# A change to a kernel

A Trainium2 kernel in raw Bass. Each change is traced through the code before it is run; then its result is given, and at the end why.

## The inputs

From the reference program:

~~~python
D_MODEL = 1024
BATCH = 1
SEQ = 256
DEPTH = 2
FOURIER_WIDTH = D_MODEL // 2
FOURIER_GROUPS = 4
CONV_WIDTH = D_MODEL // 2
CONV_KERNEL = 31
HEAD_DIM = 64
N_Q_HEADS = D_MODEL // HEAD_DIM
N_KV_HEADS = N_Q_HEADS // 4
WINDOW = 128
BLOCK = 128
ROPE_THETA = 10000.0
N_EXPERTS = 16
EXPERT_FF = D_MODEL
CAPACITY_FACTOR = 2
EPS = 1e-6
N_EVEN = (DEPTH + 1) // 2
N_ODD = DEPTH // 2
F32 = jnp.float32
DEPTH_2 = 1
GRID_W = 64
CTX_LEN = 256
N_MIX_GROUPS = 4
D_GROUP = D_MODEL // N_MIX_GROUPS
D_MIX = N_MIX_GROUPS * D_GROUP
A_HEADS = 4
A_QK = 32
A_V = D_GROUP // A_HEADS
Q_BLOCK = 128
ROPE_BASE = 10000.0
B_HEADS = 4
B_DIM = D_GROUP // B_HEADS
WIN_R = 8
WIN_C = 16
POOL_SIZES = (2, 4, 8, 16)
POOL_CH = D_GROUP // len(POOL_SIZES)
HY_CH = D_GROUP
HY_ORDER = 2
HY_SHORT = 3
HY_BANDS = 16
HY_EMB = 1 + 2 * HY_BANDS
HY_HIDDEN = 64
HY_SIN_FREQ = 1.0
HY_MIN_DECAY = math.log(1e-2) / 1.5
HY_MAX_DECAY = math.log(1e-2) / 0.3
N_EXPERT_GROUPS = 4
TOPK_GROUPS = 1
TOP_K = 2
def setup_inputs(seed=0):
    out = dict(first_inputs(seed))
    for name, value in second_inputs(seed + 1).items():
        if name != "x":
            out[name + "_2"] = value
    return out
def setup_inputs(seed=0):
    import zlib
    import numpy as np
    out = dict(_drawn_inputs(seed))
    spreads = {}
    factors = {'mix_norm_g': 8.0,
     'ffn_norm_g': 3.786,
     'conv_b': 3.47,
     'conv_ln_g': 8.0,
     'conv_ln_b': 8.0,
     'attn_sink': 8.0,
     'router_b': 8.0,
     'b_rpb_2': 34.04,
     'a_lambda_2': 3.678,
     'pool_scale_2': 2.865}
    for name, (base, spread) in spreads.items():
        noise = np.random.default_rng([zlib.crc32(name.encode()), seed]).standard_normal(out[name].shape)
        drawn = base * np.exp(spread * noise) if base else spread * noise
        out[name] = jnp.asarray(drawn.astype(out[name].dtype))
    for name, factor in factors.items():
        out[name] = (out[name] * factor).astype(out[name].dtype)
    return out
~~~

## The kernel

This version passes the check below. Parts that the changes do not touch are left out, as marked.

~~~python
import math
from contextlib import ExitStack
import numpy as np
import concourse.bass as bass
from concourse import mybir
F32 = mybir.dt.float32
I32 = mybir.dt.int32
U32 = mybir.dt.uint32
ALU = mybir.AluOpType
ACT = mybir.ActivationFunctionType
X = mybir.AxisListType.X
P = 128
D = 1024
KD = D // P
SEQ = 256
NT = SEQ // P
# ... lines 17 to 19 left out
PAD = TAPS // 2
GROUPS = HALF // P
E = 16
CAP = 2 * SEQ // E
ROOM = 64
# ... lines 25 to 54 left out
GATE_ROW = {0: 1, 2: 2, 4: 3, 5: 4}
def shape_constants():
# ... lines 57 to 63 left out
    wide = np.zeros((P, 2, 2, P))
# ... lines 65 to 127 left out
def build(nc, A, WHERE):
    with ExitStack() as ctx:
        def sb(name, shape, dt=F32):
            return ctx.enter_context(nc.sbuf_tensor(name, shape, dt))
        sems, made = {}, {}
        def S(name):
            if name not in sems:
                sems[name] = ctx.enter_context(nc.semaphore(name))
            return sems[name]
        def then(eng, ins, name):
            made[name] = made.get(name, 0) + 1
            ins.then_inc(S(name), 1)
            eng.wait_ge(S(name), made[name])
# ... lines 141 to 146 left out
        ps = ctx.enter_context(nc.psum_tensor("ps", [P, 8, 512], F32))
        ring = sb("ring", [P, SLOTS, PIECE])
        x = sb("x", [P, NT, D])
        xn = sb("xn", [P, NT, D])
        hT = sb("hT", [P, KD, SEQ])
        tmp = sb("tmp", [P, NT, D])
        gate = sb("gate", [P, D])
# ... lines 154 to 156 left out
        last_gain = sb("last_gain", [P, D])
# ... lines 158 to 160 left out
        gate_rows = sb("gate_rows", [P, 6, 512])
# ... lines 162 to 195 left out
        wide = C("wide").rearrange("p (c n m) -> p c n m", c=2, n=2)
# ... lines 197 to 200 left out
        ss, inv, rstd, root = small[:, 0:2], small[:, 2:4], small[:, 4:6], small[:, 6:8]
# ... lines 202 to 208 left out
        def place_free(sp, n, more=0):
# ... lines 210 to 261 left out
        ye = experts_area(SEQ)
# ... lines 263 to 377 left out
        ye3 = routed_area(512)
        spread3 = routed_area(SEQ)
        dense_area = Area()
        acc = dense_area(NT, D)
# ... lines 382 to 688 left out
                then(dve, v.tensor_scalar(fa[0:64, :], ps[0:64, 6, 0:SEQ], b, None, ALU.add), "filter_out")
# ... lines 690 to 702 left out
                then(dve, v.tensor_scalar(fnorm, ps[:, 6, :], EPS, None, ALU.add), "filter_out")
# ... lines 704 to 750 left out
        def pool_block2(pool, load_gate_bias):
            pool.wait_ge(S("x_ready"), 8)
            pool.dma_start(gate_rows[:, 0:4, :].rearrange("p a f -> p (a f)"), A["dft"]).then_inc(S("b2_const"), 16)
# ... lines 754 to 756 left out
            pool.wait_ge(S("x_ready"), 10)
            pool.dma_start(last_gain[:, :], A["final_g"].broadcast_to([P, D])).then_inc(S("last_gain"), 16)
# ... lines 759 to 769 left out
            pool.dma_start(xn[:, :, :].rearrange("p a b -> p (a b)"), A["pool_m"]).then_inc(S("pool_m"), 16)
            pool.wait_ge(S("scores2_ps"), N2)
            load_gate_bias_now(pool)
            pool.wait_ge(S("x_ready"), 12)
            pool.dma_start(gate[:, :], A["ada_b_2"][0, 5 * D:6 * D].rearrange("(a f) -> a f", a=1)
                           .broadcast_to([P, D])).then_inc(S("gate_bias"), 16)
        def load_gate_bias_now(pool):
            pool.dma_start(gate[:, :], A["ada_b_2"][0, 2 * D:3 * D].rearrange("(a f) -> a f", a=1)
                           .broadcast_to([P, D])).then_inc(S("gate_bias"), 16)
# ... lines 779 to 783 left out
        def in_a_done(eng, T):
            if T == 0:
                eng.wait_ge(S("in_ps"), 1)
            else:
                eng.wait_ge(S("piece_used"), P_IN2 + 4)
        def pT2_count(g):
            return g + 1 if g < 8 else 8 + 2 * (g - 7)
        def pe_block2(pe, mm, tr, transposed_norm, h_ready, gate_row):
# ... lines 792 to 804 left out
            pe.wait_ge(S("gate_added"), 4)
# ... lines 806 to 812 left out
            for T in range(NT):
                for q in range(4):
                    for kk in range(2):
# ... lines 816 to 819 left out
                        if T == 1 and kk == 1:
                            last.then_inc(S("piece_used"), 1)
# ... lines 822 to 839 left out
            def pool_in(bank):
                for T in range(NT):
                    for k in range(KD):
                        last = mm(ps[:, bank, SEQ * T:SEQ * T + SEQ], hT[:, k, P * T:P * T + P],
                                  wide_in(4 + k // 2)[:, k % 2, 512:768], k + T == 0, k == KD - 1)
                        if T == 1 and k % 2 and k < KD - 1:
                            last.then_inc(S("piece_used"), 1)
# ... lines 847 to 854 left out
            def long_conv(o, step):
# ... lines 856 to 873 left out
                else:
                    pe.wait_ge(S("y_spec"), o + 1)
                    for c in range(2):
                        for kt in range(2):
                            first = mm(ps[:, 7, SEQ * c:SEQ * c + SEQ], yspec[:, 0, kt, P * c:P * c + P], ivc[:, kt, :],
                                       c + kt == 0, False)
                            if o == 0 and (c, kt) in ((0, 0), (0, 1), (1, 0)):
                                first.then_inc(S("piece_used"), 1)
# ... lines 882 to 884 left out
            def out_part(T, i):
# ... lines 886 to 892 left out
                if T == 1:
                    last.then_inc(S("piece_used"), 1)
# ... lines 895 to 931 left out
            def x_turned(T, banks):
                pe.wait_ge(S("x_ready"), 11 + T)
# ... lines 934 to 958 left out
            for g in range(N2 + 1):
# ... lines 960 to 1010 left out
                if g == 11:
                    pe.wait_ge(S("ycat2_ready"), 1)
                    mm(ps[:, 7, :], wide[:, 1, 1, :], gate_rows[:, 4, :], True, True).then_inc(S("gate_ps"), 1)
# ... lines 1014 to 1065 left out
            pe.wait_ge(S("xn_act"), 8)
# ... lines 1067 to 1082 left out
        def pe_dense(pe, mm, tr, h_ready):
            pe.wait_ge(S("gate_ready"), GATE_ROW[5])
# ... lines 1085 to 1091 left out
            with pe.Fori(0, E // 4) as i:
                for u in range(4):
                    n = P_MOE_C + 6 * u
                    for s in range(2):
                        for q in range(2):
# ... lines 1097 to 1105 left out
                            last.then_inc(S("piece_used"), 1)
                    pe.wait_ge(S("hid2_ready"), u + 1 + 4 * i)
                    for q in range(2):
# ... lines 1109 to 1116 left out
                        last.then_inc(S("piece_used"), 1)
# ... lines 1118 to 1120 left out
        def pe_routed(pe, mm, tr):
            def gather(c, k, out):
                n = ROOM * len(chunk_experts(c))
                for T in range(NT):
                    last = mm(out[:, 0:n], xn[:, T, P * k:P * k + P], onehot3[:, c % 2, T, 0:n],
                              k % 2 == 0 and T == 0, T == NT - 1)
                return last
            def scatter(e):
                pe.wait_ge(S("ye3_ready"), e + 1)
                for T in range(NT):
                    for c in range(2):
# ... lines 1132 to 1138 stand in the diff
                n = P_MOE_C + 6 * e
                c, u = e // CHUNK, e % CHUNK
                for s in range(2):
# ... lines 1142 to 1147 left out
                    for q in range(2):
# ... lines 1149 to 1156 left out
                        last.then_inc(S("piece_used"), 1)
# ... lines 1158 to 1160 left out
                if e == 1:
                    pe.wait_ge(S("gate_ready"), GATE_ROW[5])
# ... lines 1163 to 1183 left out
                if e:
                    pe.wait_ge(S("ye3_ready"), e)
                for q in range(2):
# ... lines 1187 to 1193 left out
                    last.then_inc(S("piece_used"), 1)
            pe.wait_ge(S("spread3_ready"), E + 1)
            scatter(E)
        def act_block2(sc_, act_, norm, hT_out, table_for):
# ... lines 1198 to 1200 left out
            for half in range(2):
                sc_.wait_ge(S("ctx_ps"), half + 1)
# ... lines 1203 to 1205 left out
            for T in range(NT):
                in_a_done(sc_, T)
                act_(pla[:, T, :], ps[:, 2 * T + 1, :], ACT.Copy).then_inc(S("in_a_act"), 1)
            def turned_out(n, bank, out):
                sc_.wait_ge(S("qk_ps"), n)
                o = out.rearrange("p a b -> p (a b)") if len(out.shape) == 3 else out
                act_(o, ps[:, bank, :], ACT.Copy).then_inc(S("qk_ready"), 1)
            def vt_out(o):
                sc_.wait_ge(S("lc_ps"), 3 * o + 1)
                act_(vt.rearrange("p t c -> p (t c)"), ps[:, 7, :], ACT.Copy).then_inc(S("vt_ready"), 1)
            turned_out(1, 4, qTa)
            turned_out(2, 5, kTa[:, 0])
# ... lines 1218 to 1229 stand in the diff
                act_(hT[:, 4:8, P * T:P * T + P], ps[:, bank, :].rearrange("p (j s) -> p j s", j=4), ACT.Copy)\
                    .then_inc(S("hT_act"), 1)
            def exponentials(T):
# ... lines 1233 to 1235 left out
            def scaled(T):
                sc_.wait_ge(S("rstd"), 7 + T)
                act_(in_order(xn[:, T, :]), dealt(x[:, T, :]), ACT.Copy, scale=rstd[:, T:T + 1])\
                    .then_inc(S("xn_act"), 1)
            for g in range(N2 + 1):
# ... lines 1241 to 1248 left out
                if g in (2, 3):
                    sc_.wait_ge(S("in_b_ps"), g - 1)
                    act_(plb[:, g - 2, :], ps[:, 5 if g == 2 else 7, :], ACT.Copy).then_inc(S("in_b_act"), 1)
# ... lines 1252 to 1258 left out
                if g == 9:
                    sc_.wait_ge(S("aside_arg"), 8)
                    act_(oa_root, oa_s, ACT.Sqrt).then_inc(S("aside_done"), 1)
# ... lines 1262 to 1280 left out
                if g:
                    sc_.wait_ge(S("o2_ps"), g)
                    if kind == "diff":
                        act_(oa[:, T, h, :], ps[:, 6, SEQ * par:SEQ * par + HD], ACT.Copy).then_inc(S("o2_ready"), 1)
# ... lines 1285 to 1288 left out
            squared(1)
            x_turned(1, 1)
            rooted(1)
            table_for(ACT.Exp)
# ... lines 1293 to 1296 left out
            sc_.wait_ge(S("fits_ready"), 1)
            count = sc_.value_load(most_i[0:1, :], min_val=0, max_val=SEQ)
            with sc_.If(count <= ROOM):
# ... lines 1300 to 1306 stand in the diff
                     ACT.Identity, scale=gain[:, 5, k:k + 1], bias=mod[:, 15, k % 4, k // 4, 1:2])\
                    .then_inc(S("xs_act"), 1)
        def act_dense(sc_, act_, hT_out):
            hT_out(6, 5, 5, 1, 0)
            with sc_.Fori(0, E // 4) as i:
                for u in range(4):
                    sc_.wait_ge(S("piece_used"), P_MOE_C + 6 * u + 2 + BODY * i)
                    act_(act2, ps[:, 0:2, :].rearrange("p b s -> p (b s)"), ACT.Silu).then_inc(S("act2_ready"), 1)
                    sc_.wait_ge(S("hid2_ready"), u + 1 + 4 * i)
        def act_routed(sc_, act_):
            for e in range(E + 1):
                n = P_MOE_C + 6 * e
                sc_.wait_ge(S("piece_used"), n + 2)
# ... lines 1320 to 1322 left out
                sc_.wait_ge(S("hidT3_ps"), e + 1)
                act_(hidT3.rearrange("p b h s -> p (b h s)"), ps[:, 5, SEQ:2 * SEQ], ACT.Copy)\
                    .then_inc(S("hidT3_ready"), 1)
# ... lines 1326 to 1334 stand in the diff
            dve.wait_ge(S("xn_dve"), 5)
            for T in range(NT):
                then(dve, v.tensor_tensor(x[:, T, :], xn[:, T, :], last_gain[:, :], ALU.mult),
                     "x_ready")
            norm(5)
            hT_out(4, 4, SITE5, 1, 0)
# ... lines 1341 to 1478 left out
            dve.wait_ge(S("gate_bias"), 16 * 5)
            dve.wait_ge(S("gate_ps"), GATE_ROW[4])
            link(v.tensor_tensor(gate[:, 0:512], ps[:, 5, :], gate[:, 0:512], ALU.add))
            then(dve, v.tensor_tensor(gate[:, 512:1024], ps[:, 7, :], gate[:, 512:1024], ALU.add), "gate_ready")
            router(2, 5, 1)
            link(v.memset(gsum, NEG))
            link(v.tensor_scalar(base, C("iota")[:, 0:E], float(ROOM), 1.0, ALU.mult, ALU.add))
            link(v.tensor_scalar(beyond, C("iota")[:, 0:E], -float(ROOM), float(ROOM * (MORE - 1)), ALU.mult, ALU.add))
            def x_turned(T, bank):
# ... lines 1488 to 1498 stand in the diff
                dve.wait_ge(S("logits_ps"), 5 + T)
                if T == 0:
                    link(v.tensor_copy(shift_logit, ps[:, bank, E:2 * E]))
                link(v.scalar_tensor_tensor(sco[:, T], ps[:, bank, 0:E], rstd[:, t], shift_logit,
# ... lines 1503 to 1540 left out
            dve.wait_ge(S("piece_used"), P_OUT2 + 4)
# ... lines 1542 to 1554 left out
            v.tensor_scalar(over, rank, float(ROOM), None, ALU.is_ge)
            for T in range(NT):
                link(v.max(spots[:, T, :], place[:, T, :]))
            onehot_part(v, link, 0, 0, 2 * ROOM)
# ... lines 1559 to 1563 left out
            link(v.tensor_scalar(most[:, 0:1], best[:, 0:1], float(ROOM), None, ALU.subtract))
            link(v.tensor_tensor(most[:, 0:1], most[:, 0:1], best[:, 1:2], ALU.max))
            link(v.tensor_copy(most_i, most[:, 0:1]))
# ... lines 1567 to 1593 stand in the diff
            for T in range(NT):
                link(v.tensor_scalar(onehot3[:, c % 2, T, o], C("iota")[:, o], here[:, T, 0:1], None, ALU.is_equal))
            for T in range(NT):
                ins = v.scalar_tensor_tensor(onehot3[:, c % 2, T, o], C("iota")[:, o], here[:, T, 1:2],
                                             onehot3[:, c % 2, T, o], op0=ALU.is_equal, op1=ALU.add)
                if T == 0:
                    link(ins)
            made["onehot3_ready"] = made.get("onehot3_ready", 0) + 1
            ins.then_inc(S("onehot3_ready"), 1)
# ... lines 1603 to 1608 left out
        def dve_dense(dve, v):
            then(dve, v.memset(acc, 0.0), "routed_chain")
            with dve.Fori(0, E // 4) as i:
                for u in range(4):
                    dve.wait_ge(S("piece_used"), P_MOE_C + 6 * u + 4 + BODY * i)
# ... lines 1614 to 1617 left out
                    dve.wait_ge(S("piece_used"), P_MOE_C + 6 * u + 6 + BODY * i)
# ... lines 1619 to 1624 left out
        def dve_routed(dve, v):
            def link(ins):
                then(dve, ins, "routed_chain")
            def build(c):
                n = ROOM * len(chunk_experts(c))
                onehot_part(v, link, c, 0 if c else 2 * ROOM, n)
# ... lines 1631 to 1633 left out
                for T in range(NT):
                    g = gates[:, T, es[0]:es[0] + len(es)] if es[0] < E else more_gate[:, T, :]
                    link(v.tensor_tensor(onegate[:, c % 2, T, 0:len(es)],
# ... lines 1637 to 1642 stand in the diff
                c, u = e // CHUNK, e % CHUNK
                if u == 0 and c + 1 < CHUNKS:
                    build(c + 1)
                dve.wait_ge(S("piece_used"), n + 4)
# ... lines 1647 to 1653 left out
                if c + 1 < CHUNKS:
                    w = ROOM * len(chunk_experts(c + 1))
                    dve.wait_ge(S("gather2_ps"), 4 + e + 1)
                    for k in (2 * u, 2 * u + 1):
# ... lines 1658 to 1664 stand in the diff
            def stream(n, src):
                if n >= SLOTS:
                    place_free(sp, n)
                load(sp, n, src)
# ... lines 1669 to 1693 left out
            sp.dma_start(x[:, :, :], A["x"].rearrange("(t p) f -> p t f", p=P)).then_inc(S("x_loaded"), 16)
            sp.dma_start(const[:, :], A["const"]).then_inc(S("const"), 16)
# ... lines 1696 to 1710 left out
            def experts(n0, layer):
                with sp.Fori(0, E // 2) as i:
                    for u in range(2):
# ... lines 1714 to 1723 left out
                        for kp in range(4):
                            n = n0 + 12 * u + 8 + kp
                            place_free(sp, n, BODY * i)
                            load(sp, n, down[:, 0, kp])
# ... lines 1728 to 1734 left out
            for g in range(16, CBS):
                ada_pieces(g)
            experts(P_MOE_B, 1)
# ... lines 1738 to 1746 stand in the diff
            pool.wait_ge(S("piece_used"), P_ADA + 9)
            pool.dma_start(gate[:, :], A["ada_b"][0, 0, 2 * D:3 * D].rearrange("(a f) -> a f", a=1).broadcast_to([P, D]))\
                .then_inc(S("gate_bias"), 16)
# ... lines 1750 to 1752 left out
            pool.dma_start(rows[:, :], A["rows"].broadcast_to([P, rows.shape[1]])).then_inc(S("routers"), 16)
            pool.dma_start(last_gain[:, :], A["final_norm_g"].broadcast_to([P, D])).then_inc(S("last_gain"), 16)
            for h in range(NA_H):
                pool.dma_start(rpb_rows[h, :, :, 0:127],
                               A["rpb"][h, 4:11].unsqueeze(1).broadcast_to([7, 64, 127]))\
                    .then_inc(S("rpb_copied"), 16)
            ada_biases = [A["ada_b"][l, j] for l in range(2) for j in range(2)]
            gate_bias = [b[2 * D:3 * D] for b in ada_biases]
            gate_bias += [A["ada_b_2"][0, 2 * D:3 * D], A["ada_b_2"][0, 5 * D:6 * D]]
            def load_gate_bias(k):
                pool.wait_ge(S("x_ready"), 2 * k)
                pool.dma_start(gate[:, :], gate_bias[k].rearrange("(a f) -> a f", a=1).broadcast_to([P, D]))\
                    .then_inc(S("gate_bias"), 16)
            load_gate_bias(1)
            pool.wait_ge(S("squares"), 4)
# ... lines 1768 to 1776 left out
        def _(pe):
            def mm(out, lhsT, rhs, start, stop):
                return pe.matmul(out, lhsT, rhs, start=start, stop=stop, skip_group_check=True)
# ... lines 1780 to 1789 left out
            def ada_piece(g, kp):
                n = ada_at(g) + kp
                loaded(pe, n)
                if g < 2:
# ... lines 1794 to 1798 left out
                    last.then_inc(S("piece_used"), 1)
# ... lines 1800 to 1806 left out
                last.then_inc(S("piece_used"), 1)
# ... lines 1808 to 1814 left out
            def adaln():
# ... lines 1816 to 1823 left out
                pe.wait_ge(S("xn_act"), 1)
                pe.wait_ge(S("xn_dve"), 1)
# ... lines 1826 to 1837 left out
            def transposed_norm(k, norms, bank0=4):
                pe.wait_ge(S("xn_act"), norms + 1)
                pe.wait_ge(S("xn_dve"), norms + 1)
# ... lines 1841 to 1850 left out
            def gate_row(site, cond, bank0=6):
                for n in range(2):
                    last = mm(ps[:, bank0 + n, :], wide[:, cond, n, :], gate_rows[:, site, :], True, True)
                last.then_inc(S("gate_ps"), 1)
            def project_out(n0, src):
                for kp in range(4):
# ... lines 1857 to 1864 left out
                    last.then_inc(S("piece_used"), 1)
            def fourier_conv():
                for kp in range(4):
# ... lines 1868 to 1879 left out
                    last.then_inc(S("piece_used"), 1)
# ... lines 1881 to 1884 left out
                for q in range(2):
# ... lines 1886 to 1892 left out
                    last.then_inc(S("piece_used"), 1)
# ... lines 1894 to 1918 left out
                def out_rows(kp, kk):
# ... lines 1920 to 1926 left out
                    if kk:
                        last.then_inc(S("piece_used"), 1)
# ... lines 1929 to 1947 left out
                for T in range(NT):
                    for kp in (2, 3):
# ... lines 1950 to 1955 left out
                        if T:
                            last.then_inc(S("piece_used"), 1)
                    if T == 0:
                        last.then_inc(S("out_ps"), 1)
            def experts(n0, layer, k, site, late):
                if layer:
                    pe.wait_ge(S("gate_ready"), 2)
# ... lines 1963 to 1965 left out
                for T in range(NT):
                    pe.wait_ge(S("x_ready"), 2 * k - 1 + T)
# ... lines 1968 to 1987 left out
                if layer == 0:
                    pe.wait_ge(S("gate_ready"), 1)
# ... lines 1990 to 2007 left out
                def scatter(e):
                    pe.wait_ge(S("ye_ready"), layer * E + e + 1)
# ... lines 2010 to 2014 left out
                pe.wait_ge(S("xn_act"), k + 1)
                pe.wait_ge(S("xn_dve"), k + 1)
# ... lines 2017 to 2019 left out
                for e in range(E):
# ... lines 2021 to 2024 left out
                    for q in range(2):
                        if e == 0 and q == 0:
                            pe.wait_ge(S("xe_dve"), 28 * layer + 4)
                        if e == 0 and q == 1:
                            pe.wait_ge(S("xe_act"), 4 * layer + 4)
                        if e and u == 0 and q == 0:
                            pe.wait_ge(S("xe_dve"), 28 * layer + 4 + 8 * c)
                        for s in range(2):
                            m = n + 4 * q + 2 * s
                            loaded(pe, m)
                            for kk in range(4):
# ... lines 2036 to 2040 left out
                                if kk % 2:
                                    last.then_inc(S("piece_used"), 1)
                    if e == 1:
                        pe.wait_ge(S("mod_copied"), copied(late + 1))
                    if e:
# ... lines 2046 to 2065 stand in the diff
                    last.then_inc(S("hidT_ps"), 1)
                    for T in range(NT):
# ... lines 2068 to 2073 stand in the diff
                        w = slot(n + 8 + kp).rearrange("p (k f) -> p k f", k=2)
                        for b in range(2):
                            for j in range(4):
                                last = mm(ps[32 * j:32 * j + 32, 7, 0:SEQ], hidT[:, b, 32 * kp:32 * kp + 32],
                                          w[:, b, SEQ * j:SEQ * j + SEQ], kp == 0 and b == 0, kp == 3 and b == 1)
                        last.then_inc(S("piece_used"), 1)
# ... lines 2080 to 2087 stand in the diff
            adaln()
            fourier_conv()
            experts(P_MOE_A, 0, 1, 1, 6)
            pe.wait_ge(S("filter_out"), 15)
# ... lines 2092 to 2099 left out
        def _(sc_):
            def act_(out, in_, f, **kw):
                return nc.scalar.activation(out, in_, f, **kw)
            def table_for(f):
                unread = next(tables)
                act_(small[:, unread:unread + 1], eps, f)
            def ada_rows(g):
                sc_.wait_ge(S("piece_used"), ada_at(g) + 4)
# ... lines 2108 to 2112 left out
                act_(mod_row[:, g % 2, :].rearrange("p (f q) -> p f q", f=4),
                     ps[:, bank, :].rearrange("p (q f) -> p f q", f=4), ACT.Copy).then_inc(S("row_copied"), 1)
# ... lines 2115 to 2129 left out
            def norm(k, late=None):
                table_for(ACT.Sqrt)
                for T in range(NT):
                    if k:
                        sc_.wait_ge(S("x_ready"), 2 * k - 1 + T)
                    else:
                        sc_.wait_ge(S("x_loaded"), 16)
                    act_(tmp[:, T, :], x[:, T, :], ACT.Square, accum_out=ss[:, T:T + 1]).then_inc(S("squares"), 1)
                if late:
                    x_turned(k, 0)
                sc_.wait_ge(S("squares"), 2 * k + 2)
                act_(root, ss, ACT.Sqrt, bias=eps, scale=1.0 / D).then_inc(S("root"), 1)
                if late:
                    x_turned(k, 1)
                    table_for(ACT.Exp)
                    if k == 3:
                        ada_rows(late)
# ... lines 2147 to 2153 stand in the diff
                else:
                    act_(xn[:, 0, :], x[:, 0, :], ACT.Copy, scale=rstd[:, 0:1]).then_inc(S("xn_act"), 1)
            def x_turned(k, T):
                sc_.wait_ge(S("hT_ps"), 4 * k + 2 * T + 2)
                act_(hT[:, 4:8, P * T:P * T + P], ps[:, 5 - 4 * T, :].rearrange("p (j s) -> p j s", j=4), ACT.Copy)\
                    .then_inc(S("hT_act"), 1)
            def hT_out(k, use, site, cond, bank0=4):
                sc_.wait_ge(S("gain_ready"), GAIN[use])
                for b in (2, 3):
                    sc_.wait_ge(S("hT_ps"), 4 * k + b + 1)
                    for j in (2 * b, 2 * b + 1):
                        q = SEQ * (j % 2)
                        act_(hT[:, j, :], ps[:, bank0 + b, q:q + SEQ], ACT.Identity, scale=gain[:, use, j:j + 1],
                             bias=mod[:, 3 * site, j % 4, j // 4, cond:cond + 1]).then_inc(S("hT_act"), 1)
            def fourier_conv():
                sc_.wait_ge(S("piece_used"), P_ADA_1)
# ... lines 2170 to 2172 left out
                for b in range(2):
                    sc_.wait_ge(S("piece_used"), P_FC_FOURIER + 2)
# ... lines 2175 to 2192 left out
                act_(sq[:, 0, :], lnb[:, 0, :], ACT.Sqrt).then_inc(S("aside_done"), 1)
# ... lines 2194 to 2199 left out
            def experts(n0, layer, k, site, late):
# ... lines 2201 to 2210 left out
                for e in range(E):
                    sc_.wait_ge(S("piece_used"), n0 + 12 * e + 8)
# ... lines 2213 to 2228 left out
        def inverse(link, v, out, root, square, spare, end=None):
# ... lines 2230 to 2233 left out
        def refine(link, v, out, root, square, end=None):
# ... lines 2235 to 2238 left out
        def _(dve):
# ... lines 2240 to 2247 left out
            def adaln():
# ... lines 2249 to 2263 left out
                for n in range(2):
                    bank = columns_at(n)[0]
                    half = mod[:, 0:2, :, n, :].rearrange("p s f c -> p f s c")
# ... lines 2267 to 2277 left out
            def bias_and_gains(b0, b1, uses):
                bias = cols[:, at("cols", "ada_b")][:, 8 * b0:8 * b1]
                flat = mod[:, b0:b1].rearrange("p b f n c -> p (b f n) c")
                link(v.tensor_tensor(flat, flat, bias.unsqueeze(2).broadcast_to([P, 8 * (b1 - b0), 3]), ALU.add))
                for use, (site, cond) in uses:
                    g = cols[:, at("cols", "norm_g")].rearrange("p (s n f) -> p s n f", s=6, n=2)[:, site]
                    then(dve, v.scalar_tensor_tensor(
                        gain[:, use, :].rearrange("p (n f) -> p n f", n=2),
                        mod[:, 3 * site + 1, :, :, cond].rearrange("p f n -> p n f"), 1.0, g,
                        op0=ALU.add, op1=ALU.mult), "gain_ready")
            def norm(k, turned=False):
                if turned:
                    x_turned(k, 0)
                dve.wait_ge(S("squares"), 2 * k + 2)
# ... lines 2292 to 2298 stand in the diff
                        .then_inc(S("xn_dve"), 1)
                else:
                    v.tensor_scalar(xn[:, 1, :], x[:, 1, :], rstd[:, 1:2], None, ALU.mult).then_inc(S("xn_dve"), 1)
# ... lines 2302 to 2305 left out
            def hT_out(k, use, site, cond, bank0=4):
                for b in (0, 1):
                    dve.wait_ge(S("hT_ps"), 4 * k + b + 1)
                    for j in (2 * b, 2 * b + 1):
                        q = SEQ * (j % 2)
                        v.tensor_scalar(hT[:, j, :], ps[:, bank0 + b, q:q + SEQ], gain[:, use, j:j + 1],
                                        mod[:, 3 * site, j % 4, j // 4, cond:cond + 1], ALU.mult, ALU.add)\
                            .then_inc(S("hT_dve"), 1)
            def gate_sum(site, bank0=6):
                dve.wait_ge(S("gate_bias"), 16 * (site + 1))
# ... lines 2316 to 2321 stand in the diff
                                          gate[:, :].rearrange("p (n f) -> p n f", n=n), ALU.mult), "dve_chain")
                then(dve, v.tensor_tensor(x[:, T, :], x[:, T, :], tmp[:, T, :], ALU.add), "x_ready")
            def update_x(banks, second=None):
                for T in range(NT):
                    if T and second:
                        dve.wait_ge(S("piece_used"), second)
                    update_tile(T, banks(T))
            def fourier_conv():
                link(v.memset(glu, 0.0))
                dve.wait_ge(S("sig_ready"), 1)
                for b in range(2):
                    ins = v.tensor_tensor(glu[:, 2 * b:2 * b + 2, PAD:PAD + SEQ],
                                          ps[:, b, :].rearrange("p (g s) -> p g s", g=2),
                                          sq[:, 2 * b:2 * b + 2, :], ALU.mult)
                then(dve, ins, "glu_ready")
                start = made["dve_chain"]
                for tap in range(TAPS):
                    for g in range(GROUPS):
                        w = col("conv_w", g * TAPS + tap)
                        src = glu[:, g, tap:tap + SEQ]
                        if tap == 0:
                            ins = v.tensor_scalar(cv[:, g, :], src, w, col("conv_b", g), ALU.mult, ALU.add)
                        else:
                            dve.wait_ge(S("dve_chain"), start + GROUPS * (tap - 1) + g + 1)
                            ins = v.scalar_tensor_tensor(cv[:, g, :], src, w, cv[:, g, :], op0=ALU.mult, op1=ALU.add)
                        made["dve_chain"] += 1
                        ins.then_inc(S("dve_chain"), 1)
                dve.wait_ge(S("dve_chain"), made["dve_chain"])
# ... lines 2350 to 2367 left out
            def router(layer, site, cond=0):
# ... lines 2369 to 2376 left out
            def experts(n0, layer, k, site, late):
# ... lines 2378 to 2383 left out
                for T in range(NT):
                    ins = v.scalar_tensor_tensor(aff[:, T], ps[:, 4, E * T:E * T + E], rstd[:, T:T + 1], shift_logit,
# ... lines 2386 to 2408 left out
                def find(c):
                    for T in range(NT):
                        ins = v.tensor_tensor(onehot[:, T, 4 * c:4 * c + 4],
# ... lines 2412 to 2423 left out
                def modulated(c, h, bank):
                    for j in range(4 * h, 4 * h + 4):
                        v.tensor_scalar(xe[:, c % 2, j, :], ps[:, bank, P * (j % 4):P * (j % 4) + P],
                                        gain[:, site, j:j + 1], mod[:, 3 * site, j % 4, j // 4, 0:1],
                                        ALU.mult, ALU.add).then_inc(S("xe_dve"), 1)
# ... lines 2429 to 2434 left out
                for e in range(E):
                    n = n0 + 12 * e
                    c, u = e // 4, e % 4
                    dve.wait_ge(S("piece_used"), n + 8)
# ... lines 2439 to 2451 stand in the diff
                        dve.wait_ge(S("mod_copied"), copied(late + 1))
# ... lines 2453 to 2466 stand in the diff
            norm(2)
# ... lines 2468 to 2474 stand in the diff
def layout(I):
    arrays, where = {}, {}
# ... lines 2477 to 2534 left out
    A = {k: nc.dram_tensor(f"in_{k}", a.shape, mybir.dt.from_np(a.dtype), kind="ExternalInput").ap()
         for k, a in arrays.items()}
# ... lines 2537 to 2540 left out
~~~

## The check

Each version is built for the chip and then run in the instruction-level simulator with its race detector on. The run must end, and the outputs must be finite and agree with the reference within bounds. A version can fail by a data race, a semaphore race, a deadlock, NaN or inf, wrong values, a read of memory that it has not written, or a refusal by the build. The simulator fills memory that was never written with NaN and refuses most reads of bytes that still belong to an earlier tile. The race detector takes semaphore waits and drains, with what follows from them, as order. Queue order serves between TensorE's matmuls and transposes, except in the row-tile case below; on another engine it does not order a compute instruction's write after an earlier compute instruction's read, whatever the distance. It also counts as data races, when nothing orders them, two engines on one PSUM bank and 32-partition quadrant, reads included; two matmuls from different row tiles of one tiling mode into one bank and quadrant; and two Pool instructions in which different Q7 cores both read or both write the same 16 partitions, the cores being counted from each operand's start partition. A wait on an engine's compute instruction covers its earlier compute instructions. Most reads of SBUF or PSUM bytes last written under another tensor's name are refused, padding included.

## Change 1, to the kernel above

~~~diff
--- before.py
+++ after.py
@@ -1132,7 +1132,8 @@
                         h = slice(ROOM * c, ROOM * c + ROOM)
                         last = mm(ps[:, 2 * T + c, :], spread3[h, P * T:P * T + P], ye3[h, :],
                                   e == 0, False)
-                last.then_inc(S("scattered2"), 1)
+                    if T == NT - 1 or e == E:
+                        last.then_inc(S("scattered2"), 1)
             pe.wait_ge(S("xs_act"), 4)
             pe.wait_ge(S("xs_dve"), 4)
             for e in range(E + 1):
@@ -1218,12 +1219,13 @@
             turned_out(3, 6, kTa[:, 1])
             sc_.wait_ge(S("aside_arg"), 7)
             act_(lam2, lam2, ACT.Exp).then_inc(S("aside_done"), 1)
-            def squared(T):
-                table_for(ACT.Sqrt)
-                sc_.wait_ge(S("x_ready"), 11 + T)
+            def squared(T, ready=11, change=True):
+                if change:
+                    table_for(ACT.Sqrt)
+                sc_.wait_ge(S("x_ready"), ready + T)
                 act_(tmp[:, T, :], x[:, T, :], ACT.Square, accum_out=ss[:, T:T + 1]).then_inc(S("squares"), 1)
-            def rooted(T):
-                sc_.wait_ge(S("squares"), 13 + T)
+            def rooted(T, squares=13):
+                sc_.wait_ge(S("squares"), squares + T)
                 act_(root[:, T:T + 1], ss[:, T:T + 1], ACT.Sqrt, bias=eps, scale=1.0 / D).then_inc(S("root"), 1)
             def x_turned(T, bank):
                 sc_.wait_ge(S("hT_ps"), 4 * 5 + 2 * T + 2)
@@ -1300,7 +1302,9 @@
                 act_routed(sc_, act_)
             with sc_.Else():
                 act_dense(sc_, act_, hT_out)
-            norm(7)
+            for T in range(NT):
+                squared(T, 13, T == 0)
+                rooted(T, 15)
         def first_chosen(sc_, act_, part, bank):
             for k in range(4, KD):
                 act_(xs[:, 0, k, 2 * ROOM * part:2 * ROOM * part + 2 * ROOM], ps[:, bank, P * (k - 4):P * (k - 4) + P],
@@ -1326,9 +1330,7 @@
                 if e == 0:
                     sc_.wait_ge(S("gather2_ps"), 4)
                     first_chosen(sc_, act_, 1, 3)
-                sc_.wait_ge(S("piece_used"), n + 6)
-                act_(ye3, ps[:, 7, :], ACT.Copy).then_inc(S("ye3_ready"), 1)
-        def dve_block2(dve, v, link, norm, hT_out, gate_sum, update_x, update_tile, router):
+        def dve_block2(dve, v, link, norm, hT_out, gate_sum, update_x, update_tile, add_tile, router):
             norm(4)
             dve.wait_ge(S("last_gain"), 16)
             dve.wait_ge(S("xn_act"), 5)
@@ -1488,11 +1490,11 @@
                 dve.wait_ge(S("hT_ps"), 4 * 5 + 2 * T + 1)
                 v.tensor_copy(hT[:, 0:4, P * T:P * T + P], ps[:, bank, :].rearrange("p (j s) -> p j s", j=4))\
                     .then_inc(S("hT_dve"), 1)
-            def root_of(T):
+            def root_of(T, squares=13, roots=7):
                 t = slice(T, T + 1)
-                dve.wait_ge(S("squares"), 13 + T)
+                dve.wait_ge(S("squares"), squares + T)
                 link(v.tensor_scalar(inv[:, t], ss[:, t], 1.0 / D, EPS, ALU.mult, ALU.add))
-                dve.wait_ge(S("root"), 7 + T)
+                dve.wait_ge(S("root"), roots + T)
                 inverse(link, v, rstd[:, t], root[:, t], inv[:, t], ss[:, t], lambda ins: then(dve, ins, "rstd"))
             def choose(T, bank):
                 t = slice(T, T + 1)
@@ -1567,27 +1569,27 @@
             then(dve, v.reduce_sum(more_gate.rearrange("p t o -> p (t o)"), over, X), "fits_ready")
             dve.wait_ge(S("gather2_ps"), 1)
             first_chosen_dve(v, 0, 4)
-            gate_sum(5, 0)
             count = dve.value_load(most_i[0:1, :], min_val=0, max_val=SEQ)
             signalled = dict(made)
             with dve.If(count <= ROOM):
                 dve_routed(dve, v)
-                update_x(lambda T: ps[:, 2 * T:2 * T + 2, :])
+                for T in range(NT):
+                    dve.wait_ge(S("scattered2"), E + 1 + T)
+                    add_tile(T, ps[:, 2 * T:2 * T + 2, :])
             made.clear()
             made.update(signalled)
             with dve.Else():
                 hT_out(6, 5, 5, 1, 0)
+                gate_sum(5, 0)
                 dve.wait_ge(S("xs_act"), 4)
                 dve.wait_ge(S("xs_dve"), 4)
                 dve_dense(dve, v)
                 update_x(lambda T: acc[:, T, :].unsqueeze(1))
-            norm(7)
             dve.wait_ge(S("last_gain"), 32)
-            dve.wait_ge(S("xn_act"), 9)
-            dve.wait_ge(S("xn_dve"), 7)
             for T in range(NT):
-                v.tensor_tensor(xn[:, T, :], xn[:, T, :], last_gain[:, :], ALU.mult)\
-                    .then_inc(S("out_ready"), 1)
+                root_of(T, 15, 9)
+                then(dve, v.scalar_tensor_tensor(xn[:, T, :], x[:, T, :], rstd[:, T:T + 1], last_gain[:, :],
+                                                 op0=ALU.mult, op1=ALU.mult), "out_ready")
         def onehot_part(v, link, c, lo, hi):
             o = slice(lo, hi)
             link(v.tensor_scalar(here, spots[:, :, 0:2], float(1 + CHUNK * ROOM * c), None, ALU.subtract))
@@ -1637,6 +1639,10 @@
                                          onehot3[:, c % 2, T, 0:n].rearrange("p (e s) -> p e s", s=ROOM).unsqueeze(2)
                                          .broadcast_to([P, len(es), 2, ROOM]),
                                          g.unsqueeze(2).unsqueeze(3).broadcast_to([P, len(es), 2, ROOM]), ALU.mult))
+            dve.wait_ge(S("gate_bias"), 16 * 6)
+            dve.wait_ge(S("gate_ps"), GATE_ROW[5])
+            v.tensor_tensor(gate[0:ROOM, 0:512], ps[0:ROOM, 0, :], gate[0:ROOM, 0:512], ALU.add)
+            then(dve, v.tensor_tensor(gate[ROOM:P, 0:512], ps[ROOM:P, 1, :], gate[ROOM:P, 512:D], ALU.add), "gate_ready")
             build(0)
             for e in range(E + 1):
                 n = P_MOE_C + 6 * e
@@ -1658,7 +1664,8 @@
                         v.tensor_scalar(xs[:, (c + 1) % 2, k, 0:w], ps[:, 6, SEQ * (k % 2):SEQ * (k % 2) + w],
                                         gain[:, 5, k:k + 1], mod[:, 15, k % 4, k // 4, 1:2], ALU.mult, ALU.add)\
                             .then_inc(S("xs_dve"), 1)
-            dve.wait_ge(S("scattered2"), E + 1)
+                dve.wait_ge(S("piece_used"), n + 6)
+                v.tensor_tensor(ye3, ps[:, 7, :], gate[:, 0:512], ALU.mult).then_inc(S("ye3_ready"), 1)
         block = ctx.enter_context(nc.Block())
         @block.sync
         def _(sp):
@@ -1738,9 +1745,10 @@
             sync_block2(sp, stream, wide_pieces, half_pieces)
             for n in range(P_END - SLOTS, P_END):
                 loaded(sp, n)
-            sp.wait_ge(S("out_ready"), 2)
-            sp.dma_start(A["out"].rearrange("(t p) f -> p t f", p=P), xn[:, :, :]).then_inc(S("stored"), 16)
-            sp.wait_ge(S("stored"), 16)
+            for T in range(NT):
+                sp.wait_ge(S("out_ready"), T + 1)
+                sp.dma_start(A["out"].rearrange("(t p) f -> p t f", p=P)[:, T, :], xn[:, T, :]).then_inc(S("stored"), 16)
+            sp.wait_ge(S("stored"), 32)
         @block.gpsimd
         def _(pool):
             pool.dma_start(cols[:, :], A["cols"]).then_inc(S("vectors"), 16)
@@ -2046,20 +2054,15 @@
                         scatter(e - 1)
                     if u in (1, 2) and c < 3:
                         if e == 1:
-                            pe.wait_ge(S("gate_added"), 2 * layer + 1)
+                            pe.wait_ge(S("gate_added"), 2 * layer + 2)
                         else:
                             pe.wait_ge(S("xe_dve"), 28 * layer + 4 * (2 * c + u))
                         if layer == 0 and e > 1:
                             pe.wait_ge(S("filter_out"), e - 1)
                         pe.wait_ge(S("onehot_ready"), 4 * layer + c + 2)
                         gather(c + 1, u - 1, 6).then_inc(S("side_ps"), 1)
-                    if e in (0, 15):
-                        if e:
-                            pe.wait_ge(S("xe_dve"), 28 * layer + 28)
-                        if layer == 0 and e:
-                            pe.wait_ge(S("filter_out"), e - 1)
-                        mm(ps[:, 6, :], wide[:, 0, e // 15, :], gate_rows[:, site, :], True, True)\
-                            .then_inc(S("side_ps"), 1)
+                    if e == 0:
+                        mm(ps[:, 6, :], wide[:, 0, 0, :], gate_rows[:, site, :], True, True).then_inc(S("side_ps"), 1)
                     pe.wait_ge(S("hid_ready"), layer * E + e + 1)
                     for b in range(2):
                         last = tr(ps[:, 7, SEQ + P * b:SEQ + P * b + P], hid[:, b:SEQ:2])
@@ -2068,6 +2071,9 @@
                         last = tr(ps[:, 4, SEQ + P * T:SEQ + P * T + P],
                                   onegate_e[:, c % 2, T, u].rearrange("p a c -> p (a c)"))
                     last.then_inc(S("spread_ps"), 1)
+                    if e == 0:
+                        pe.wait_ge(S("gate_added"), 2 * layer + 1)
+                        mm(ps[:, 6, :], wide[:, 0, 1, :], gate_rows[:, site, :], True, True).then_inc(S("side_ps"), 1)
                     pe.wait_ge(S("hidT_ready"), layer * E + e + 1)
                     for kp in range(4):
                         loaded(pe, n + 8 + kp)
@@ -2080,8 +2086,6 @@
                     if layer == 0 and e:
                         if u in (1, 2) and c < 3:
                             pe.wait_ge(S("xe_dve"), 4 + 4 * (2 * c + u))
-                        if e == 15:
-                            pe.wait_ge(S("gate_added"), 2)
                         pe_filters(pe, mm, tr, e - 1)
                 pe.wait_ge(S("spread_ready"), layer * E + E)
                 scatter(E - 1)
@@ -2147,7 +2151,7 @@
                 else:
                     scaled(k)
             def scaled(k):
-                sc_.wait_ge(S("rstd"), k + 1 + (k > 6))
+                sc_.wait_ge(S("rstd"), k + 1)
                 if k in (1, 3):
                     act_(in_order(xn[:, 0, :]), dealt(x[:, 0, :]), ACT.Copy, scale=rstd[:, 0:1])\
                         .then_inc(S("xn_act"), 1)
@@ -2292,7 +2296,7 @@
                 link(v.tensor_scalar(inv, ss, 1.0 / D, EPS, ALU.mult, ALU.add))
                 if turned:
                     x_turned(k, 1)
-                dve.wait_ge(S("root"), k + 1 + (k > 6))
+                dve.wait_ge(S("root"), k + 1)
                 inverse(link, v, rstd, root, inv, ss, lambda ins: then(dve, ins, "rstd"))
                 if k in (1, 3):
                     v.tensor_scalar(in_order(xn[:, 1, :]), dealt(x[:, 1, :]), rstd[:, 1:2], None, ALU.mult)\
@@ -2316,6 +2320,18 @@
                 dve.wait_ge(S("gate_ps"), GATE_ROW[site])
                 then(dve, v.tensor_tensor(gate[:, :].rearrange("p (n f) -> p n f", n=2), ps[:, bank0:bank0 + 2, :],
                                           gate[:, :].rearrange("p (n f) -> p n f", n=2), ALU.add), "gate_ready")
+            def gate_half(layer, site, half):
+                dve.wait_ge(S("side_ps"), 8 * layer + half + 1)
+                dve.wait_ge(S("gate_bias"), 16 * (site + 1))
+                for j in (2 * half, 2 * half + 1):
+                    r = slice(32 * j, 32 * j + 32)
+                    ins = v.tensor_tensor(gate[r, 0:SEQ], ps[r, 6, SEQ * (j % 2):SEQ * (j % 2) + SEQ],
+                                          gate[r, SEQ * j:SEQ * j + SEQ], ALU.add)
+                then(dve, ins, "gate_added")
+            def add_tile(T, bank):
+                n = bank.shape[1]
+                x_ = x[:, T, :].rearrange("p (n f) -> p n f", n=n)
+                then(dve, v.tensor_tensor(x_, bank, x_, ALU.add), "x_ready")
             def update_tile(T, bank):
                 n = bank.shape[1]
                 then(dve, v.tensor_tensor(tmp[:, T, :].rearrange("p (n f) -> p n f", n=n), bank,
@@ -2439,13 +2455,10 @@
                     dve.wait_ge(S("act_ready"), layer * E + e + 1)
                     v.tensor_tensor(hid, act, ps[:, 5, 0:SEQ], ALU.mult).then_inc(S("hid_ready"), 1)
                     if u in (1, 2) and c < 3:
-                        dve.wait_ge(S("side_ps"), 8 * layer + 2 * c + u + 1)
+                        dve.wait_ge(S("side_ps"), 8 * layer + 2 * c + u + 2)
                         modulated(c + 1, u - 1, 6)
-                    if e in (0, 15):
-                        b = slice(512 * (e // 15), 512 * (e // 15) + 512)
-                        dve.wait_ge(S("side_ps"), 8 * layer + (1 if e == 0 else 8))
-                        dve.wait_ge(S("gate_bias"), 16 * (site + 1))
-                        then(dve, v.tensor_tensor(gate[:, b], ps[:, 6, :], gate[:, b], ALU.add), "gate_added")
+                    if e == 0:
+                        gate_half(layer, site, 0)
                     if e == 0:
                         columns_out(late)
                         columns_out(late + 1)
@@ -2453,14 +2466,17 @@
                         bias_and_gains(late, late + 2, [(5, (5, 1)) if layer else (2, (2, 0))])
                     dve.wait_ge(S("spread_ps"), layer * E + e + 1)
                     v.tensor_copy(spread, ps[:, 4, SEQ:2 * SEQ]).then_inc(S("spread_ready"), 1)
+                    if e == 0:
+                        gate_half(layer, site, 1)
                     if u == 0 and c < 3:
                         weigh(c + 1)
                     dve.wait_ge(S("piece_used"), n + 12)
-                    v.tensor_copy(ye, ps[:, 7, 0:SEQ]).then_inc(S("ye_ready"), 1)
+                    v.tensor_tensor(ye, ps[:, 7, 0:SEQ], gate[:, 0:SEQ], ALU.mult).then_inc(S("ye_ready"), 1)
                     if layer == 0 and e:
                         dve_filters(dve, v, link, e - 1)
                 dve.wait_ge(S("scattered"), (layer + 1) * E)
-                update_x(lambda T: ps[:, 0:4, SEQ * T:SEQ * T + SEQ])
+                for T in range(NT):
+                    add_tile(T, ps[:, 0:4, SEQ * T:SEQ * T + SEQ])
             adaln()
             fourier_conv()
             experts(P_MOE_A, 0, 1, 1, 6)
@@ -2468,7 +2484,7 @@
             hT_out(2, 2, 2, 0, 0)
             dve_attention(dve, v, link, gate_sum, update_x, bias_and_gains, router, columns_out)
             experts(P_MOE_B, 1, 3, 3, 16)
-            dve_block2(dve, v, link, norm, hT_out, gate_sum, update_x, update_tile, router)
+            dve_block2(dve, v, link, norm, hT_out, gate_sum, update_x, update_tile, add_tile, router)
 def columns(a):
     a = np.asarray(a)
     return np.ascontiguousarray(a.reshape(-1, P).T)
~~~

### Trace

1. The hunks in the diff's order.
 - PE `scatter`: `scattered2` is now incremented per tile when `e == E`.
 - ACT `squared`/`rooted`: gain parameters; the last norm runs per tile instead of `norm(7)`.
 - ACT `act_routed`: the write of `ye3` from bank 7 is removed.
 - `dve_block2`: takes `add_tile`; `root_of` gains parameters.
 - DVE branch: `gate_sum(5, 0)` moves from before the `If` into the `Else`, after `hT_out(6, ...)`; the `If` arm uses `add_tile` instead of `update_x`; the final output uses `root_of` and one fused op.
 - `dve_routed`: builds the gate in `gate[:, 0:512]` from banks 0 and 1; writes `ye3` multiplied by the gate.
 - SP: stores per tile.
 - PE/DVE `experts`: gate matmuls into bank 6 move to e == 0, `side_ps` is renumbered, `gate_half` is added, `ye` is gated, and `add_tile` ends the layer.
 - `norm`: the `k > 6` terms go.

2. `scatter`. For e = 0..15 only T = 1 increments, giving 16. For e = 16 both T increment, giving 17 and 18. DVE waits `E + 1 + T` = 17, then 18, and reads banks 0–1, then 2–3. PE writing banks 2–3 while DVE reads banks 0–1 touches different banks. The counts meet.

3. Last norm on ACT. `squared(0, 13, True)` waits x_ready 13, `squared(1, 13, False)` waits 14; `rooted(T, 15)` waits squares 15 and 16. Earlier tiles used squares 13 and 14, so these are the next two. DVE `root_of(T, 15, 9)` waits squares 15 + T and root 9 + T, where the previous pair was 7 and 8. The numbers agree. `ss[:, 1:2]` is a different column from the `ss[:, 0:1]` that `inverse` uses as scratch for T = 0.

4. Layer gate in `experts`. The down product puts features 256j..256j+255 in partitions 32j..32j+31. `gate_half` half 0 takes j = 0, 1 from bank 6 columns 0 and 256; half 1 takes j = 2, 3 from the second gate matmul. Each writes `gate[r, 0:SEQ]` from `gate[r, SEQ*j:...]`, on disjoint partitions, so the features match `ye`. PSUM and SBUF operands share a quadrant, with only one SBUF tensor input.

5. `side_ps` numbering. Per layer: e = 0 gives 1 and 2; the gathers at u = 1, 2 for c = 0, 1, 2 give 3..8. DVE waits `2c + u + 2`: c = 0, u = 1 gives 3; c = 2, u = 2 gives 8. The total remains 8 per layer. `gate_added`: half 0 makes `2*layer + 1`, which PE awaits before the second matmul into bank 6; half 1 makes `2*layer + 2`, which PE awaits at e == 1 before its gather. Could DVE block on half 1 while PE waits for DVE? PE issues the second matmul after `spread_ps` and before its `hidT_ready` wait; DVE increments `gate_added` in half 0 before its `spread_ps` wait. No cycle appears there. At the end block 2 waits for `gate_added` 4, which is reached.

6. Gate buffer reuse. The next `load_gate_bias(k)` waits `x_ready` 2k, produced by `add_tile`, after the last read of `gate` by `ye` on the same engine. The check counts a wait on a DVE instruction as covering its earlier ones, so this closes.

7. Routed gate. `gate[0:64, 0:512]` takes bank 0, and `gate[64:128, 0:512]` takes bank 1 plus `gate[64:128, 512:D]`. Scatter uses rows `64c..64c+63` of `ye3` for feature half c, so the layout fits. PE's wait for `gate_ready` 4 at e == 1 is met by this `then`. The `ye3` write waits `piece_used` n + 6 as ACT's did, and PE still awaits `ye3_ready` e before the next product in bank 7.

8. The `made` bookkeeping around the branch. `then` waits for a count kept in Python while the code is emitted, so it must equal the number of increments on the path that runs. The code saves `signalled = dict(made)`, emits the `If` arm, restores the dict, emits the `Else` arm, and continues with the `Else` arm's counts. Both arms must therefore add equally to any counter used later. Question: do they?
 - Before: each arm ran `update_x`, and `update_tile` has two `then`s, "dve_chain" and "x_ready". Each arm added dve_chain +2 and x_ready +2. The arms' unequal work uses a separate name, "routed_chain".
 - After, `If` arm: `dve_routed` defines its own `link` on "routed_chain"; the gate sum adds gate_ready +1; `add_tile` has a single `then` on "x_ready", twice. The printed lines give dve_chain +0, x_ready +2, gate_ready +1.
 - After, `Else` arm: `gate_sum` gives gate_ready +1; `update_x(lambda T: acc...)` gives dve_chain +2 and x_ready +2.
 x_ready and gate_ready balance; dve_chain does not.

9. Is dve_chain waited on after the branch? `root_of` begins with `link(v.tensor_scalar(inv...))`, using the `link` handed to `dve_block2`. Its definition is left out, but `fourier_conv` calls it and then reads `start = made["dve_chain"]` as the running count, and the routed code shadows it with a different chain name. On that reading, with value s at the branch, the routed path leaves the semaphore at s. The first `link` after the branch sets made to s + 3, increments to s + 1 and waits for s + 3. DVE is the only engine printed as raising it, and DVE itself is stopped. `out_ready` never comes, SP waits for ever.

10. The dense arm, if the data selects it. `hT_out(6, 5, 5, 1, 0)` waits for `hT_ps` 25 from banks 0–3. Banks 0 and 1 hold the gate product, and `pe_dense` opens with a wait for `gate_ready` 4 before it goes on. DVE now raises that only after `hT_out`. The transposes are in left-out lines, but a use of banks 0–3 must come after the gate sum has read banks 0 and 1, so they appear to sit behind that wait. DVE and PE would then wait on each other.

11. Output store. Each `xn[:, T, :]` DMA waits `out_ready` T + 1 and the two add to 32, so the last wait is right if reached.

12. Weighing. Gate arithmetic, bank use and `side_ps` counts hold. The routed path is expected to stop at the first `link` after the branch, two short on dve_chain, on every schedule. The dense path is likely to stop earlier at `hT_out`. Both are hangs, so a deadlock is forecast.

Verdict before the run: it deadlocks (chance of passing: 4 in 100).

### Result

The version deadlocked.

~~~text
DeadlockException: Deadlock detected!
simulate(): machine quiescent with 5 timeline(s) still parked — deadlock:
  Core 0: DVE waits for an instruction of its own.
  The program has branches, so an instruction said to be still to come may never run.
  Core 0: DVE is stuck at I-11175 (EventSemaphore, just before kernel.py:2234): dve_chain (Sem249) is 476 and must be >= 478. DVE I-11176 (Reciprocal, kernel.py:2234) would add 1, but comes 1 instruction after this wait, on the same engine; 6 more instructions would add to it.
  Core 0: SP is stuck at I-709 (DMACopy, kernel.py:1750): out_ready (Sem112) is 0 and must be >= 1. DVE I-11184 (TensorScalarPtr, kernel.py:1591) would add 1, but comes 5 instructions after I-11175, where DVE is stuck; 1 more instruction would add to it.
  Core 0: ACT is stuck at I-11206 (EventSemaphore, just after kernel.py:2106): barrier_Pool_Activation_PE_DVE_SP_release (Sem97) is 0 and must be >= 1. PL I-11215 (EventSemaphore) would add 4, but comes 1 instruction after I-11214, where PL is stuck.
  Core 0: PE is stuck at I-11208 (EventSemaphore): barrier_Pool_Activation_PE_DVE_SP_release (Sem97) is 0 and must be >= 1. PL I-11215 (EventSemaphore) would add 4, but comes 1 instruction after I-11214, where PL is stuck.
  Core 0: PL is stuck at I-11214 (EventSemaphore, just after kernel.py:774): barrier_Pool_Activation_PE_DVE_SP_gather (Sem96) is 2 and must be >= 4. SP I-11211 (Drain, just after kernel.py:1750) would add 1, but comes 3 instructions after I-709, where SP is stuck; 1 more instruction would add to it.
~~~

## Trying a fix

Steps 8 and 9 hold: `dve_chain` at 476, needing 478, is the `Else` arm's two products counted from `update_x` but never raised. They need a counter unused after the branch, `gate_added`. Likely too, per step 10, `gate_sum` must precede `hT_out`.

~~~diff
--- before.py
+++ after.py
@@ -1580,10 +1580,12 @@
             made.update(signalled)
             with dve.Else():
+                gate_sum(5, 0)
                 hT_out(6, 5, 5, 1, 0)
-                gate_sum(5, 0)
                 dve.wait_ge(S("xs_act"), 4)
                 dve.wait_ge(S("xs_dve"), 4)
                 dve_dense(dve, v)
-                update_x(lambda T: acc[:, T, :].unsqueeze(1))
+                for T in range(NT):
+                    then(dve, v.tensor_tensor(tmp[:, T, :], acc[:, T, :], gate[:, :], ALU.mult), "gate_added")
+                    add_tile(T, tmp[:, T, :].unsqueeze(1))
             dve.wait_ge(S("last_gain"), 32)
             for T in range(NT):
~~~

Both arms now add nothing to `dve_chain`, two to `x_ready` and one to `gate_ready`, so the first `link` after the branch waits for 476, the count reached. The routed arm's instructions stay as they were. The extra `gate_added` counts come after every printed PE wait on that name. The remaining risk is a race or wrong values in the final norm or the gated expert outputs, which the deadlock could have hidden. Chance of passing: 85 in 100.

The patched version passed the check.

The run confirms that with the product off `dve_chain` the program ends with values in bounds; it was not run on a chip. The patch cures the imbalance, keeps the rest of the change and adds no wait to the routed arm. The dense arm was built, but no run shown executes it, so its borrowed `gate_added` counts are untested. Moving `gate_sum(5, 0)` rests on a guess at left-out lines of `pe_dense` and is unproven.

## Why change 1 failed

A counter whose build-time count is waited on after the branch must gain equally in both arms. This comes from the code: `then` takes its wait value from `made`, and after the branch `made` holds the `Else` arm's counts. Before the change both arms ran `update_x`, so they gained alike. A chip would hang too, since nothing else can raise the semaphore; the Trainium skill's page on debugging hangs lists unsatisfiable semaphore waits as a cause.

The trace in hindsight. Steps 8 and 9 decided it, and they hold. The failing run also bears out that the left-out `link` counts on "dve_chain", which step 9 inferred.

Step 10's second hang rested on left-out lines of `pe_dense`. The patched version puts `gate_sum(5, 0)` back ahead of `hT_out(6, 5, 5, 1, 0)`, the order from before the change. The failing run's count fits the routed arm, and no run shown executes the dense arm, so whether the failing version would also have hung there stays open.

To carry over. When a change alters the work in one arm of a runtime branch, total the increments of each counter in both arms; any counter whose build-time count is used after the branch must gain the same in each.
